# A change to a kernel

A Trainium2 kernel in Tile. Each change is traced through the code before it is run; then its result is given, and at the end why.

## The inputs

From the reference program:

~~~python
D_MODEL = 1024
BATCH = 1
SEQ = 256
DEPTH = 1
HEAD_DIM = 64
N_HEADS_A = 8
N_KV_A = 2
GQA_GROUP = N_HEADS_A // N_KV_A
N_HEADS_B = 8
WIDTH_A = N_HEADS_A * HEAD_DIM
WIDTH_B = N_HEADS_B * HEAD_DIM
KV_WIDTH_A = N_KV_A * HEAD_DIM
IN_WIDTH = WIDTH_A + 2 * KV_WIDTH_A + 3 * WIDTH_B
D_FF = 2816
CONV_WIDTH = 3
GRID_W = 64
ROPE_THETA = 10000.0
ROPE_AXIS_DIM = HEAD_DIM // 2
Q_BLOCK = 128
DIL_BLOCK = 64
DILATED_PATTERNS = ((128, 1), (512, 4), (2048, 16))
NORM_EPS = 1e-6
NEG_INF = -1e30
DEPTH_2 = 2
CTX_LEN = 256
ATT_HEADS = 8
ATT_HEAD_DIM = 64
ATT_QK_DIM = ATT_HEADS * 2 * ATT_HEAD_DIM
ATT_V_DIM = ATT_HEADS * 2 * ATT_HEAD_DIM
ROPE_BASE = 10000.0
ROPE_PAIRS = ATT_HEAD_DIM // 4
SSD_D_INNER = 2 * D_MODEL
SSD_HEAD_DIM = 64
SSD_HEADS = SSD_D_INNER // SSD_HEAD_DIM
SSD_GROUPS = 8
SSD_STATE = 128
SSD_CONV = 5
SSD_CHUNK = 128
SSD_CONV_DIM = SSD_D_INNER + 2 * SSD_GROUPS * SSD_STATE
D_FF_2 = 4 * D_MODEL
N_BRANCH = 2
N_MOD = 6
_drawn_inputs = setup_inputs
def setup_inputs(seed=0):
    out = dict(first_inputs(seed))
    for name, value in second_inputs(seed + 1).items():
        if name != "x":
            out[name + "_2"] = value
    return out
def setup_inputs(seed=0):
    import zlib
    import numpy as np
    out = dict(_drawn_inputs(seed))
    spreads = {}
    factors = {'conv_b': 4.52,
     'norm_mix_g_2': 4.553,
     'conv_b_2': 8.0,
     'ssd_d_2': 8.0,
     'ssd_norm_g_2': 7.683,
     'lambda_q1_2': 4.79,
     'lambda_k1_2': 8.0,
     'lambda_q2_2': 8.0,
     'lambda_k2_2': 8.0,
     'attn_subln_g_2': 8.0}
    for name, (base, spread) in spreads.items():
        noise = np.random.default_rng([zlib.crc32(name.encode()), seed]).standard_normal(out[name].shape)
        drawn = base * np.exp(spread * noise) if base else spread * noise
        out[name] = __import__('jax').numpy.asarray(drawn.astype(out[name].dtype))
    for name, factor in factors.items():
        out[name] = (out[name] * factor).astype(out[name].dtype)
    return out
~~~

## The kernel

This version passes the check below. Parts that the changes do not touch are left out, as marked.

~~~python
import math
from contextlib import ExitStack
from itertools import islice
import numpy as np
import concourse.bacc as bacc
import concourse.bass as bass
import concourse.tile as tile
from concourse import mybir
from concourse.bass_utils import run_bass_kernel_spmd
F32 = mybir.dt.float32
F32R = mybir.dt.float32r
I32 = mybir.dt.int32
# ... lines 13 to 18 left out
P = 128
SEGS = (slice(256, 512), slice(0, 256))
EPS = 1e-6
ADD, SUB, MUL, MIN, MAX = ALU.add, ALU.subtract, ALU.mult, ALU.min, ALU.max
# ... lines 23 to 45 left out
def bmid(ap, n):
    p, w = ap.shape
    return ap.rearrange("p (o w) -> p o w", o=1).broadcast_to([p, n, w])
def blast(ap, n):
    p, w = ap.shape
# ... lines 51 to 56 stand in the diff
    ([("ga", 0), ("ga", 1), ("ga", 2), ("ga", 3), ("gs", 0)],
     [[("ao", 0)], [("ao", 1)], [("ao", 2)], [("ao", 3)], [("gs", 1)], [], [("gs", 2)], [("gs", 3)]]),
)
class Stream:
    def __init__(self, gen, carry=False):
        self.gen, self.credit, self.carry = gen, 0, carry
    def run(self, columns):
        self.credit = columns + (self.credit if self.carry else 0)
        while self.credit > 0:
            n = next(self.gen, None)
            if n is None:
                break
            self.credit -= n
class Build:
    def __init__(self, tc, aps, es, stop=None):
        self.tc, self.nc, self.a, self.es, self.stop = tc, tc.nc, aps, es, stop
        self.pin = False
    def pool(self, name, bufs=1, space=None, reuse=None, side=None):
        kw = {} if side is None else {"side": side}
        if space is not None:
            kw["space"] = space
        if reuse:
            kw["reuse_waits"] = reuse
        return self.tc.tile_pool(name=name, bufs=bufs, **kw)
    def wload(self, src, nk=8, cols=256):
        nc = self.nc
        raw = self.wraw.tile([P, 8, 256], F32, tag="raw", name="raw")
        nc.sync.dma_start(raw[:, :nk, :cols], src)
        w = []
        for c in range(0, cols, 128):
            hi = self.whl.tile([P, 8, 128], F32R, tag="whi", name="whi")
            lo = self.whl.tile([P, 8, 128], F32R, tag="wlo", name="wlo")
            r = raw[:, :nk, c:c + 128]
            h = hi[:, :nk, :]
            nc.scalar.copy(h, r)
            nc.vector.tensor_tensor(out=lo[:, :nk, :], in0=r, in1=h.bitcast(F32), op=SUB)
            w.append((hi, lo))
        return w
    def wloadB(self, src, pool, bufs):
        nc = self.nc
        raw = self.wraw.tile([P, 8, 256], F32, tag="raw", name="raw")
# ... lines 98 to 105 left out
    def mmA_g(self, out, w, m, x, tok, nk=8, k0=0, start=True, stop=True):
        whi, wlo = w[m]
        xhi, xlo = x
        for k in range(nk):
            a, b = whi[:, k, :], wlo[:, k, :]
            xh, xl = xhi(k0 + k, tok), xlo(k0 + k, tok)
            self.mmul(out, a, xh, start=start and k == 0, stop=False)
            self.mmul(out, a, xl, start=False, stop=False)
            self.mmul(out, b, xh, start=False, stop=stop and k == nk - 1)
            yield 3 * (tok.stop - tok.start)
# ... lines 116 to 127 left out
        for _ in self.mm2_g(*args, **kw):
            pass
    def mmA(self, *args, **kw):
        for _ in self.mmA_g(*args, **kw):
            pass
    def mmH_g(self, out, w, m, x, segs, **kw):
        for t in segs:
            yield from self.mmA_g(out[:, t], w, m, x, t, **kw)
    def mmH(self, *args, **kw):
        for _ in self.mmH_g(*args, **kw):
            pass
    def mmB_g(self, out, w, x, tok, ks=range(8), start=True):
        whi, wlo = w
# ... lines 141 to 149 left out
        for _ in self.mmB_g(*args, **kw):
# ... lines 151 to 164 left out
        for _ in range(3):
# ... lines 166 to 169 left out
    def fnorm(self, src, kts, n, dim, pool):
        nc = self.nc
        acc = pool.tile([P, n], F32, tag="sqa", name="sqa")
        for i, k in enumerate(kts):
            if i == 0:
                nc.scalar.activation(out=acc, in_=src(k), func=AF.Square)
            else:
                sq = pool.tile([P, n], F32, tag="sq", name="sq", bufs=2)
                nc.scalar.activation(out=sq, in_=src(k), func=AF.Square)
                nc.vector.tensor_tensor(out=acc, in0=acc, in1=sq, op=ADD)
        return self.rstd([acc], n, dim, pool)
    def rstd(self, accs, n, dim, pool, between=None):
        nc = self.nc
        nt = n // P
        ps = self.psC.tile([P, 512], F32, tag="C", name="psn")
        for t in range(nt):
            for i, acc in enumerate(accs):
                self.mmul(ps[:, t:t + 1], acc[:, t * P:(t + 1) * P], self.one1[:, :1], start=i == 0, stop=i == len(accs) - 1,
                          skip_group_check=True)
        v = pool.tile([P, nt], F32, tag=f"nv{nt}", name="nv")
        nc.vector.tensor_scalar(out=v, in0=ps[:, :nt], scalar1=1.0 / dim, scalar2=EPS, op0=MUL, op1=ADD)
        ti = pool.tile([P, nt], F32, tag=f"nti{nt}", name="nti")
        y = pool.tile([P, nt], F32, tag=f"nty{nt}", name="nty")
        nc.vector.tensor_scalar(out=ti.bitcast(I32), in0=v.bitcast(I32), scalar1=1, scalar2=None,
                                op0=ALU.arith_shift_right)
        nc.vector.tensor_scalar(out=y.bitcast(I32), in0=ti.bitcast(I32), scalar1=-1.0,
                                scalar2=float(0x5F3759DF), op0=MUL, op1=ADD)
        for c in (-3.0, -12.0, -768.0):
            for t in range(nt):
                o = slice(t, t + 1)
                nc.vector.tensor_scalar(out=ti[:, o], in0=y[:, o], scalar1=y[:, o], scalar2=v[:, o], op0=MUL, op1=MUL)
            for t in range(nt):
                o = slice(t, t + 1)
                nc.vector.scalar_tensor_tensor(out=y[:, o], in0=ti[:, o], scalar=c, in1=y[:, o], op0=ADD, op1=MUL)
        dg = pool.tile([P, n], F32, tag=f"ndg{nt}", name="ndg")
        pr = self.psC.tile([P, 512], F32, tag="C", name="psr")
        if between:
            between()
        for t in range(nt):
            o = slice(t * P, (t + 1) * P)
            self.last = nc.vector.tensor_scalar(out=dg[:, o], in0=self.con("ident"), scalar1=y[:, t:t + 1], scalar2=-1.0 / 8192,
                                                op0=MUL, op1=MUL).ins
            self.mmul(pr[:, o], self.one1, dg[:, o], start=True, stop=True)
        return pr[:, :n]
    def vec(self, k, i=0, n=None):
        o = VEC_O[k] + i
        return self.vecs[:, o:o + (VEC_W[k] if n is None else n)]
# ... lines 217 to 219 left out
    def con(self, k):
        o = CON_O[k]
        return self.cons[:, o:o + CON_W[k]]
    def setup(self):
        nc, a, es = self.nc, self.a, self.es
        cp = self.cp = es.enter_context(self.pool("const"))
        self.wraw = es.enter_context(self.pool("wraw", 3))
        self.hp = es.enter_context(self.pool("hp"))
        self.dr = es.enter_context(self.pool("dr", space=DRAM))
        self.mm = es.enter_context(self.pool("mm", 3, space=PSUM))
        self.psA = es.enter_context(self.pool("psA", 2, space=PSUM))
        self.psB = es.enter_context(self.pool("psB", 1, space=PSUM))
        self.psC = es.enter_context(self.pool("psC", 1, space=PSUM))
        self.psD = es.enter_context(self.pool("psD", 1, space=PSUM))
        self.cons = cp.tile([P, CON_N], F32, name="cons")
        self.vecs = cp.tile([P, VEC_N], F32, name="vecs")
        self.one1 = cp.tile([P, P], F32, name="one1")
        nc.vector.memset(self.one1, 1.0)
    def hview(self, hi, lo):
        return (lambda k, t: hi[:, k, t], lambda k, t: lo[:, k, t])
    def transpose(self, out, in_):
        n = in_.shape[0]
        i = self.nc.tensor.transpose(out, in_, self.con("ident")[:n, :n])
        if self.pin:
            self.tc.keep_in_program_order(i)
    def mmul(self, *args, **kw):
        i = self.nc.tensor.matmul(*args, **kw)
        if self.pin:
            self.tc.keep_in_program_order(i)
    def ada_start(self, wk):
        nc, a, cp = self.nc, self.a, self.cp
# ... lines 251 to 262 left out
        self.mod = [cp.tile([P, 48, 2], F32, name=f"mod{l}") for l in range(2)]
    def ada(self, l, j, pool):
        for _ in self.ada_g(l, j, pool, (self.psD, "D")):
# ... lines 266 to 269 left out
        raw = pool.tile([P, 8, 256], F32, tag="araw", name="araw", bufs=2)
# ... lines 271 to 275 left out
        ps = psum[0].tile([P, 512], F32, tag=psum[1], name="psada")
# ... lines 277 to 298 left out
    def modcoef(self, l, which, g, col):
        nc = self.nc
        t = self.cp.tile([P, 8], F32, tag=f"A{which}{col}", name="Acoef")
        nc.vector.scalar_tensor_tensor(out=t, in0=self.mod[l][:, which * 8:which * 8 + 8, col], scalar=1.0,
                                       in1=g, op0=ADD, op1=MUL)
        return t
    def block1(self, xl, xc):
        nc, a = self.nc, self.a
        S = 256
        tk = slice(0, S)
        self.pin = True
# ... lines 310 to 317 left out
            raw = self.wraw.tile([P, 8, 256], F32, tag="raw", name="raw")
# ... lines 319 to 324 left out
            pskv = self.mm.tile([P, 512], F32, tag="mm", name="pskv")
# ... lines 326 to 342 left out
                    sq = wa.tile([P, S], F32, tag="sq", name="sq", bufs=2)
# ... lines 344 to 361 left out
                gs = wa.tile([P, 2, 64], F32, name="gs" + nm)
# ... lines 363 to 370 left out
            qT = {nm: wa.tile([P, n, S], F32, name="T" + nm) for nm, n in (("qa", 4), ("qb", 4), ("kb", 4), ("ka", 2))}
# ... lines 372 to 402 left out
                ps = self.mm.tile([P, 512], F32, tag="mm", name="psqk")
# ... lines 404 to 410 left out
                pt = self.mm.tile([P, 512], F32, tag="mm", name="ptq")
# ... lines 412 to 464 left out
                ps = self.psA.tile([P, 512], F32, tag="A", name="pss")
# ... lines 466 to 485 left out
                pt = self.psB.tile([P, 512], F32, tag="B", name="ptp")
# ... lines 487 to 538 left out
                    pso[c] = self.mm.tile([P, 512], F32, tag="mm", name="psx")
# ... lines 540 to 587 left out
            self.whl = self.es.enter_context(self.pool("whl", 4, reuse="tile"))
# ... lines 589 to 605 left out
                    ps = self.mm.tile([P, 512], F32, tag="mm", name="psx")
                    for m in range(2):
                        if c == 3 and m == 1:
                            ps1 = self.mm.tile([P, 512], F32, tag="mm", name="psx")
# ... lines 610 to 630 left out
            def between():
                for _ in ad:
                    pass
# ... lines 634 to 638 left out
        with ExitStack() as es:
            wk = es.enter_context(self.pool("ffn", reuse="tile"))
# ... lines 641 to 643 left out
            hx = self.hview(hhi, hlo)
# ... lines 645 to 652 left out
            for m in range(22):
                w = self.wload(a["w_up"][m]) if m > 1 else ups[m]
                ps = self.mm.tile([P, 512], F32, tag="mm", name="psu")
# ... lines 656 to 662 left out
                for i, u in enumerate(us):
                    ci = 2 * m + i
                    y = wk.tile([P, S], F32, tag=f"cy{i}", name="cy", bufs=4)
                    nc.scalar.activation(out=y, in_=u, func=AF.Identity, scale=self.v1("cw", 44 + ci, 1),
                                         bias=self.v1("cb", ci, 1))
# ... lines 668 to 671 left out
                    ys.append(y)
# ... lines 673 to 675 left out
                if m in (4, 9, 14, 19):
                    self.ada(0, NADA + 1 + m // 5, wk)
# ... lines 678 to 683 stand in the diff
                    w = self.wload(a["w_down"][c, :, k0:k0 + nk, :], nk=nk)
                    for m in range(2):
# ... lines 686 to 694 stand in the diff
        xa = wk.tile([P, 8, n], F32, tag="araw", name="xa", bufs=2)
        r = self.fnorm(lambda k: x[:, k, :], range(8), n, 1024, wk)
        for k in range(8):
            nc.vector.tensor_scalar(out=xa[:, k, :], in0=x[:, k, :], scalar1=A[:, k:k + 1], scalar2=None, op0=MUL)
        for k in range(8):
            t, h = xa[:, k, :], hi[:, k, t0:t0 + n]
            nc.vector.tensor_tensor(out=t, in0=t, in1=r, op=MUL)
            nc.scalar.activation(out=h, in_=t, func=AF.Identity, bias=B(k))
            nc.vector.scalar_tensor_tensor(out=lo[:, k, t0:t0 + n], in0=t, scalar=B(k), in1=h.bitcast(F32), op0=ADD, op1=SUB)
# ... lines 704 to 773 stand in the diff
        att = []
        with ExitStack() as es:
            wk = es.enter_context(self.pool("att", reuse="tile"))
# ... lines 777 to 801 left out
            lat, ctx = slice(0, 256), slice(256, 512)
            def v_g(p, t2s):
# ... lines 804 to 806 left out
                for t2 in t2s:
                    ps = self.mm.tile([P, 512], F32, tag="mm", name="psv2")
                    for t in range(2):
                        tt = 2 * t2 + t
# ... lines 811 to 817 stand in the diff
                def put_k(src, t):
                    for c in range(2):
                        for o in (c, 1 - c):
                            nc.scalar.copy(khh[c][half(o), t], src[half(c)])
                        nc.vector.tensor_tensor(out=klo[half(c), t], in0=src[half(c)], in1=khh[c][half(c), t].bitcast(F32), op=SUB)
                def put_q(src, t):
                    for c in range(2):
# ... lines 825 to 832 stand in the diff
                ps = self.mm.tile([P, 512], F32, tag="mm", name="psq2")
                yield from self.mmA_g(ps[:, :NQ], w, 0, hx, slice(0, NQ))
                qr = rope(ps[:, lat])
                if not lat_only:
                    put_q(ps[:, ctx], ctx)
                put_q(qr, lat)
# ... lines 839 to 849 left out
            def scores(h, us):
# ... lines 851 to 858 left out
                for c in range(2):
                    ps = self.psA.tile([P, 512], F32, tag="A", name="pss2")
# ... lines 861 to 868 left out
                    for i, u in enumerate(us):
                        nc.scalar.activation(out=pt_[:, i * kw:(i + 1) * kw], in_=ps[:, i * kw:(i + 1) * kw], func=AF.Exp,
                                             scale=0.125, bias=mx[:, i:i + 1], accum_out=sm[:, c, u:u + 1])
# ... lines 872 to 882 left out
                pb = self.psB.tile([P, 512], F32, tag="B", name="ptp2")
# ... lines 884 to 912 left out
            def headout(h, o2):
                pb = self.psD.tile([P, 512], F32, tag="D", name="pto2")
                for u in range(nu):
                    self.transpose(pb[:, u * 128:(u + 1) * 128], o2[:, u, :])
                if not lat_only or h % 2 == 0:
                    head["o"] = (self.op.tile([P, 512], F32R, tag="op", name="ahi"), self.op.tile([P, 512], F32R, tag="op", name="alo"))
                ohi, olo = head["o"]
                o = slice((h % 2) * 256, (h % 2) * 256 + 256) if lat_only else slice(0, 512)
                ahi, alo = ohi[:, o], olo[:, o]
# ... lines 922 to 932 stand in the diff
            n, prs, pts, done = len(units), {}, {}, None
            for i in range(n + 2):
                if i < n:
                    h, us = units[i]
# ... lines 937 to 942 stand in the diff
                    done = None
                if i > 1:
# ... lines 945 to 948 left out
                bg.run(step)
                if 0 < i <= n:
                    pts[i - 1] = turn(prs.pop(i - 1))
                bg.run(step)
# ... lines 953 to 959 stand in the diff
        tq = slice(0, NQ)
        ax = (lambda k, t: att[k][0][:, t], lambda k, t: att[k][1][:, t])
        ths = []
        if saved:
            for m in range(2 * NQ // 512):
                th = wk.tile([P, 512], F32, tag="th", name="th", bufs=2)
                nc.sync.dma_start(self.cols(th, NQ), self.rows(self.t2d, c, m, NQ))
                ths.append(th)
# ... lines 968 to 973 left out
                ps = self.mm.tile([P, 512], F32, tag="mm", name="psao")
# ... lines 975 to 981 left out
    def cols(self, t, NQ):
        return t.rearrange("p (o t) -> p o t", t=NQ)
    def gate_g(self, l, g, hx, NQ, c, wk, tags, ths, dst):
        nc = self.nc
        tq = slice(0, NQ)
# ... lines 987 to 990 left out
                ps = self.mm.tile([P, 512], F32, tag="mm", name="ps" + g)
# ... lines 992 to 998 left out
    def fill_g(self, l, jobs, hx, att, NQ, wk, tags=("th", "th")):
# ... lines 1000 to 1004 left out
    def ssd(self, l, hx, NQ, att):
        nc, a = self.nc, self.a
        lat_only = NQ == 256
        tq = slice(0, NQ)
# ... lines 1009 to 1011 left out
        with ExitStack() as es:
# ... lines 1013 to 1034 left out
                ps = self.mm.tile([P, 512], F32, tag="mm", name="psB")
                yield from self.mmA_g(ps, w, 0, hx, slice(0, 512))
                conv(ps, 512, 16 + g, BT)
                ps = self.mm.tile([P, 512], F32, tag="mm", name="psC")
# ... lines 1039 to 1044 left out
                    ps = self.mm.tile([P, 512], F32, tag="mm", name="psxs")
# ... lines 1046 to 1054 left out
                        ps = self.mm.tile([P, 512], F32, tag="mm", name="psz")
# ... lines 1056 to 1062 left out
            for _ in front_g(0):
                pass
            def products(g, us):
                if g < 7:
                    yield from front_g(g + 1)
                yield from z_g(g, us)
                yield from self.fill_g(l, PLAN[l][1][g], hx, att, NQ, wk)
                if g == 7:
# ... lines 1071 to 1077 stand in the diff
                bg = Stream(products(g, us))
                total = 48 * NQ + (24 * (1536 + NQ) if g < 7 else 0) + 48 * NQ * sum(2 if j == "o" else 1 for j, _ in PLAN[l][1][g])
                if g == 7:
# ... lines 1081 to 1083 left out
                bg.run(step)
                pb = self.psB.tile([P, 512], F32, tag="B", name="ptB")
# ... lines 1086 to 1101 left out
                    pb = self.psB.tile([P, 512], F32, tag="B", name="ptx")
# ... lines 1103 to 1120 left out
                        ps = self.psD.tile([P, 512], F32, tag="D", name="psst")
# ... lines 1122 to 1161 left out
                        py_[0] = self.psA.tile([P, 512], F32, tag="A", name="psy").rearrange("p (j t) -> p j t", j=2)
# ... lines 1163 to 1245 left out
            self.pso = [self.mm.tile([P, 512], F32, tag="mm", name="psso") for _ in range(NQ // 256)]
        outs = [self.pso[m * NQ // 512][:, m * NQ % 512:m * NQ % 512 + NQ] for m in range(2)]
        yx = (lambda k, t: ys[k][0][:, t], lambda k, t: ys[k][1][:, t])
        yield from self.mm2_g(outs, w, yx, slice(0, NQ), k0=8 * kh, start=i == 0, stop=i == 1)
# ... lines 1250 to 1254 left out
    def merge_mlp(self, l, hx, ys, NQ, xsrc, es_x, es_op):
        nc, a = self.nc, self.a
        last = l == 1
        tq = slice(0, NQ)
        cols = range(NQ // 256)
        lat, ctx = slice(0, 256), slice(256, 512)
        xp = es_x.enter_context(self.pool(f"x{l + 1}", reuse="tile", side="right"))
        ea = ExitStack()
        ar = ea.enter_context(self.pool("ar", reuse="tile", side="right"))
# ... lines 1264 to 1272 stand in the diff
                for kt in range(8):
                    t = wk.tile([P, 512], F32, tag="yr", name="yr", bufs=3)
                    nc.sync.dma_start(t, self.yd[kt])
# ... lines 1276 to 1278 left out
            xs = []
            for c in range(4):
                th = thg[:, 2 * c:2 * c + 2, :]
                t2 = [wk.tile([P, 512], F32, tag="t2", name="t2", bufs=3) for _ in range(NQ // 256)]
# ... lines 1283 to 1310 left out
            for k in range(8):
                mh = self.op.tile([P, 512], F32R, tag="op", name="mh")
                ml = self.op.tile([P, 512], F32R, tag="op", name="ml")
                self.split(mh[:, tq], ml[:, tq], thg[:, k, :])
                ms.append((mh, ml))
            mx = (lambda k, t: ms[k][0][:, t], lambda k, t: ms[k][1][:, t])
            m2 = self.cp.tile([P, 8, 2], F32, tag="m2", name="m2")
            nc.vector.tensor_scalar(out=m2, in0=self.mod[l][:, 16:24, :], scalar1=0.5, scalar2=None, op0=MUL)
            h = self.new_h()
            A = [self.modcoef(l, 4, self.vec(f"nmlp{l}"), col) for col in cols]
            B = lambda col, k, n=1: self.mod[l][:, 24 + k:24 + k + n, col]
# ... lines 1322 to 1327 stand in the diff
                t = slice(256 * col, 256 * col + 256)
                ps = self.mm.tile([P, 512], F32, tag="mm", name="pso")
                yield from self.mm2_g([ps[:, :256], ps[:, 256:]], w2[c], mx, t)
                x2 = xs[col][:, 2 * c:2 * c + 2, :]
                for m in range(2):
# ... lines 1333 to 1369 stand in the diff
                nc.vector.tensor_tensor(out=h[1][:, :, 256:258], in0=blast(B(0, 0, 8), 2), in1=h[0][:, :, 256:258].bitcast(F32), op=SUB)
                for c in range(4):
                    run(o2_g(c, 0))
            else:
                for job in ((0, 1), (0, 0), (1, 1), (1, 0), (2, 1), (3, 1)):
# ... lines 1375 to 1383 stand in the diff
            wk = es.enter_context(self.pool("mlp", reuse="tile"))
            hx = self.hview(*h)
            hid = {}
# ... lines 1387 to 1391 left out
            def up1(c, t, w):
                ps = self.mm.tile([P, 512], F32, tag="mm", name="psm1")
                self.mm2([ps[:, :256], ps[:, 256:]], w, hx, t)
                u = wk.tile([P, 512], F32, tag="rl", name="rl", bufs=2)
                nc.scalar.activation(out=u, in_=ps, func=AF.Relu)
                nc.vector.tensor_tensor(out=u, in0=u, in1=u, op=MUL)
                for m in range(2):
                    hidden(2 * c + m, t, u[:, m * 256:m * 256 + 256])
            def lift(c, m, ps):
                u = wk.tile([P, 256], F32, tag="rl", name="rl", bufs=2)
# ... lines 1402 to 1411 left out
                        ps = self.mm.tile([P, 512], F32, tag="mm", name="psm1")
# ... lines 1413 to 1417 left out
                            u = wk.tile([P, NQ], F32, tag="rl", name="rl", bufs=2)
# ... lines 1419 to 1424 left out
            def down(q, toks):
                for c in range(4):
                    w = self.wload(a["w_m2"][l, c, q])
                    for m in range(2):
                        k = 2 * c + m
                        ps = self.mm.tile([P, 512], F32, tag="mm", name="psm2")
                        self.mmA(ps[:, toks], w, m, dx, toks, k0=8 * q)
                        for col in cols:
                            t = slice(col * 256, (col + 1) * 256)
                            if t.start >= toks.start and t.stop <= toks.stop:
# ... lines 1435 to 1447 stand in the diff
                    for m in range(2):
                        lift(c, m, pss[c][m])
# ... lines 1450 to 1457 stand in the diff
                run(ad)
            self.pin = False
            up(range(2, 4))
# ... lines 1461 to 1481 stand in the diff
            d = self.dr.tile([P, 8, 256], F32, tag=f"xd{l}{col}", name=f"xd{l}{col}")
# ... lines 1483 to 1494 stand in the diff
        nc, a = self.nc, self.a
        self.setup()
        ex = ExitStack()
        xp = ex.enter_context(self.pool("x0", side="right"))
        xl = xp.tile([P, 8, 256], F32, name="xl")
# ... lines 1500 to 1523 stand in the diff
    row = lambda v: np.broadcast_to(np.asarray(v, np.float32).reshape(1, -1), (P, np.asarray(v).size))
    out = np.zeros((P, VEC_N), np.float32)
# ... lines 1526 to 1564 left out
    ar = (tok // 64).astype(np.float32)[:, None] * inv
    ac = (tok % 64).astype(np.float32)[:, None] * inv
# ... lines 1567 to 1589 left out
def wtile(w, cols=256):
# ... lines 1591 to 1599 left out
    cols = np.concatenate([64 * np.arange(10)[:, None] + ROPE1, np.arange(640, 2304).reshape(-1, 64)])
# ... lines 1601 to 1609 left out
    q, k, v, z, xs, B, C, dt, ga, gs = (w[:, :, a:b] for a, b in (
        (0, 1024), (1024, 2048), (2048, 3072), (3072, 5120), (5120, 7168), (7168, 8192), (8192, 9216),
        (9216, 9280), (9280, 10304), (10304, 11328)))
    pair = lambda x, y: np.stack([x.reshape(1024, 8, 128), y.reshape(1024, 8, 128)], 2).reshape(1024, 2048)
    d["w_qk"] = L(lambda l: wtile(pair(q[l], k[l])))
# ... lines 1615 to 1618 left out
    d["w_dt"] = L(lambda l: wtile(np.concatenate([dt[l], np.zeros((1024, 64), np.float32)], 1), 128)[0])
# ... lines 1620 to 1639 left out
~~~

## The check

Each version is built for the chip and then run in the instruction-level simulator with its race detector on. The run must end, and the outputs must be finite and agree with the reference within bounds. A version can fail by a data race, a semaphore race, a deadlock, NaN or inf, wrong values, a read of memory that it has not written, or a refusal by the build. The simulator fills memory that was never written with NaN and refuses most reads of bytes that still belong to an earlier tile. Tile gives a tile its slot at its first write; tiles of one tag take their slots in the order in which the code first writes them, while other ready work may be reordered; a deadlock over slots is found when the kernel is built. The race detector takes semaphore waits and drains, with what follows from them, as order. Queue order serves between TensorE's matmuls and transposes, except in the row-tile case below; on another engine it does not order a compute instruction's write after an earlier compute instruction's read, whatever the distance. It also counts as data races, when nothing orders them, two engines on one PSUM bank and 32-partition quadrant, reads included; two matmuls from different row tiles of one tiling mode into one bank and quadrant; and two Pool instructions in which different Q7 cores both read or both write the same 16 partitions, the cores being counted from each operand's start partition. A wait on an engine's compute instruction covers its earlier compute instructions. Most reads of SBUF or PSUM bytes last written under another tensor's name are refused, padding included.

## Change 1, to the kernel above

~~~diff
--- before.py
+++ after.py
@@ -51,6 +51,7 @@
     return ap.rearrange("p (w o) -> p w o", o=1).broadcast_to([p, w, n])
 ROPE1 = np.arange(64).reshape(2, 2, 16).transpose(1, 0, 2).reshape(-1)
 B1_STEP = [7] * 12 + [3.2] * 6
+DT_STEP = (1, 4, 5, 6)
 NADA = 4
 PLAN = (
     ([("gs", 0), ("gs", 1), ("gs", 2)], [[("o", 0)], [("o", 1)], [("o", 2)], [("o", 3)], [], [], [], [("gs", 3)]]),
@@ -678,6 +679,8 @@
             gx = self.hview(ghi, glo)
             h0 = self.new_h()
             self.mix_h(0, xc, 1, wk, h0)
+            accs, A = [], self.modcoef(0, 1, self.vec("nmix0"), 0)
+            xa = wk.tile([P, 8, 256], F32, tag="araw", name="xa", bufs=2)
             for c in range(4):
                 ps = [self.mm.tile([P, 512], F32, tag="mm", name=f"psd{m}") for m in range(2)]
                 for k0, nk in ((0, 8), (8, 8), (16, 6)):
@@ -686,9 +689,11 @@
                         self.mmA(ps[m][:, :S], w, m, gx, tk, nk=nk, k0=k0, start=k0 == 0, stop=k0 == 16)
                 for m in range(2):
                     nc.vector.tensor_tensor(out=xl[:, 2 * c + m, :], in0=ps[m][:, :S], in1=xl[:, 2 * c + m, :], op=ADD)
+                self.settle(xl[:, 2 * c:2 * c + 2, :], c, accs, lambda c: wk.tile([P, 512], F32, tag="sq" + "0113"[c], name="sqx"), xa, A)
                 if c < 3:
                     self.ada(0, NADA + 5 + c, wk)
-        return h0
+            first = self.lead(0, h0, accs, xa)
+        return h0, first
     def modulated(self, wk, x, t0, A, B, hi, lo):
         nc = self.nc
         n = 256
@@ -704,70 +709,112 @@
     def mix_h(self, l, x, col, wk, h):
         A = self.modcoef(l, 1, self.vec(f"nmix{l}"), col)
         self.modulated(wk, x, 256 * col, A, lambda k: self.mod[l][:, k, col:col + 1], *h)
+    def settle(self, x2, c, accs, tile, xa=None, A=None):
+        nc = self.nc
+        sq = tile(c).rearrange("p (m t) -> p m t", m=2)
+        nc.scalar.activation(out=sq, in_=x2, func=AF.Square)
+        if c in (1, 2):
+            nc.vector.tensor_tensor(out=accs[0], in0=accs[0], in1=sq, op=ADD)
+        else:
+            accs.append(sq)
+        for m in range(2 if xa is not None else 0):
+            k = 2 * c + m
+            nc.vector.tensor_scalar(out=xa[:, k, :], in0=x2[:, m], scalar1=A[:, k:k + 1], scalar2=None, op0=MUL)
+    def norm(self, accs, between=None):
+        return self.rstd([s[:, m] for s in accs for m in range(2)], 256, 1024, self.cp, between)
+    def apply(self, xa, r, B, h, t0):
+        nc = self.nc
+        for k in range(8):
+            t, o = xa[:, k, :], slice(t0, t0 + 256)
+            hh = h[0][:, k, o]
+            nc.vector.tensor_tensor(out=t, in0=t, in1=r, op=MUL)
+            nc.scalar.activation(out=hh, in_=t, func=AF.Identity, bias=B(k))
+            nc.vector.scalar_tensor_tensor(out=h[1][:, k, o], in0=t, scalar=B(k), in1=hh.bitcast(F32), op0=ADD, op1=SUB)
+    def run_g(self, g, n=99):
+        for _ in islice(g, n):
+            pass
+    def lead(self, l, h, accs, xa):
+        self.pin = True
+        hx = self.hview(*h)
+        lat, ctx = SEGS[1], SEGS[0]
+        wd = self.wload(self.a["w_dt"][l], cols=128)
+        wq = self.wload(self.a["w_qk"][l, 0])
+        pd = self.mm.tile([P, 512], F32, tag="mm", name="psdt")
+        pk = self.mm.tile([P, 512], F32, tag="mm", name="psk2")
+        part = lambda t: (self.mmA_g(pd[:, t], wd, 0, hx, t), self.mmA_g(pk[:, t], wq, 1, hx, t))
+        gd, gk = part(ctx)
+        def between():
+            self.run_g(gd)
+            self.run_g(gk, 5)
+        r = self.norm(accs, between)
+        self.apply(xa, r, lambda k: self.mod[l][:, k, 0:1], h, 0)
+        self.run_g(gk)
+        for _ in zip(*part(lat)):
+            pass
+        return pd, pk, wq
     def new_h(self):
         return (self.hp.tile([P, 8, 512], F32R, tag="hhi", name="hhi"), self.hp.tile([P, 8, 512], F32R, tag="hlo", name="hlo"))
-    def dt_part(self, l, hx, lat_only):
-        nc, a = self.nc, self.a
-        with ExitStack() as es:
-            wk = es.enter_context(self.pool("dtw", reuse="tile"))
-            w = self.wload(a["w_dt"][l], cols=128)
-            ps = self.mm.tile([P, 512], F32, tag="mm", name="psdt")
-            self.mmH(ps, w, 0, hx, SEGS)
-            T = lambda n: wk.tile([64, 512], F32, name=n)
-            v, e, w1, q, dtT = T("dv"), T("de"), T("dw"), T("dq"), T("dtT")
-            nc.scalar.activation(out=v, in_=ps[:64], func=AF.Identity, bias=self.vec(f"dtb{l}")[:64])
-            nc.vector.scalar_tensor_tensor(out=e, in0=v, scalar=-1.0, in1=v, op0=MUL, op1=MAX)
-            nc.scalar.activation(out=e, in_=e, func=AF.Exp, scale=-1.0)
-            nc.vector.tensor_scalar(out=w1, in0=e, scalar1=2.0, scalar2=None, op0=ADD)
-            nc.vector.reciprocal(out=w1, in_=w1)
-            nc.vector.tensor_tensor(out=e, in0=e, in1=w1, op=MUL)
-            nc.vector.tensor_tensor(out=w1, in0=e, in1=e, op=MUL)
-            nc.vector.tensor_scalar(out=q, in0=w1, scalar1=1.0 / 19, scalar2=None, op0=MUL)
-            for j in (17, 15, 13, 11, 9, 7, 5, 3):
-                nc.vector.scalar_tensor_tensor(out=q, in0=q, scalar=1.0 / j, in1=w1, op0=ADD, op1=MUL)
-            nc.vector.scalar_tensor_tensor(out=q, in0=q, scalar=1.0, in1=e, op0=ADD, op1=MUL)
-            nc.vector.tensor_scalar(out=v, in0=v, scalar1=0.0, scalar2=None, op0=MAX)
-            nc.vector.scalar_tensor_tensor(out=dtT, in0=q, scalar=2.0, in1=v, op0=MUL, op1=ADD)
-            an = wk.tile([64, 1], F32, name="an")
-            nc.scalar.activation(out=an, in_=self.vec(f"alog{l}")[:64], func=AF.Exp)
-            nc.vector.tensor_scalar(out=an, in0=an, scalar1=-1.0, scalar2=None, op0=MUL)
-            daT = e
-            nc.vector.tensor_scalar(out=daT, in0=dtT, scalar1=an, scalar2=None, op0=MUL)
-            cp = self.cp
-            R4 = lambda n: cp.tile([P, 4, 64], F32, tag=n, name=n)
-            self.dt_tok, self.dk, self.dec, self.cs_tok = R4("dttok"), R4("dk"), R4("dec"), R4("cstok")
-            da_tok = wk.tile([P, 4, 64], F32, name="datok")
-            pt = self.psB.tile([P, 512], F32, tag="B", name="ptdt")
-            for c in range(4):
-                self.transpose(pt[:, c * 64:(c + 1) * 64], dtT[:, c * 128:(c + 1) * 128])
-            for c in range(4):
-                self.transpose(pt[:, 256 + c * 64:256 + (c + 1) * 64], daT[:, c * 128:(c + 1) * 128])
-            nc.vector.tensor_copy(self.dt_tok, pt[:, :256].rearrange("p (c h) -> p c h", c=4))
-            nc.vector.tensor_copy(da_tok, pt[:, 256:].rearrange("p (c h) -> p c h", c=4))
-            pc = self.psD.tile([P, 512], F32, tag="D", name="pscs")
-            for c in range(4):
-                for d, m in enumerate(("mf", "mb")):
-                    self.mmul(pc[32 * d:32 * d + 32, c * 128:(c + 1) * 128], da_tok[:, c, 32 * d:32 * d + 32],
-                                     self.con(m), start=True, stop=True, skip_group_check=True)
-            csT = wk.tile([64, 4, 128], F32, name="csT")
-            nc.vector.tensor_copy(csT, pc[:64].rearrange("p (c l) -> p c l", c=4))
-            self.csd = self.dr.tile([4, 64, 128], F32, tag=f"csd{l}", name=f"csd{l}")
-            nc.sync.dma_start(self.csd.rearrange("c h l -> h c l"), csT)
-            pt = self.psB.tile([P, 512], F32, tag="B", name="ptcs")
-            for c in range(4):
-                self.transpose(pt[:, c * 64:(c + 1) * 64], csT[:, c, :])
-            nc.vector.tensor_copy(self.cs_tok, pt[:, :256].rearrange("p (c h) -> p c h", c=4))
-            pd = self.psD.tile([P, 512], F32, tag="D", name="psdec")
-            self.mmul(pd[:, :256], self.one1, da_tok.rearrange("p c h -> p (c h)"), start=True, stop=True)
-            p3 = pd[:, :256].rearrange("p (c h) -> p c h", c=4)
-            nc.scalar.activation(out=self.dec, in_=p3, func=AF.Exp)
-            nc.vector.tensor_tensor(out=self.dk, in0=p3, in1=self.cs_tok, op=SUB)
-            nc.scalar.activation(out=self.dk, in_=self.dk, func=AF.Exp)
-            nc.vector.tensor_tensor(out=self.dk, in0=self.dk, in1=self.dt_tok, op=MUL)
-            if lat_only:
-                for c, o, h in ((2, 3, slice(0, 32)), (3, 2, slice(32, 64))):
-                    nc.vector.tensor_tensor(out=self.dk[:, c, h], in0=self.dk[:, c, h], in1=self.dec[:, o, h], op=MUL)
-    def attention(self, l, hx, NQ):
+    def dt_g(self, l, ps, lat_only):
+        nc = self.nc
+        T = lambda n: self.op.tile([P, 512], F32R, tag="op", name=n).bitcast(F32)[:64]
+        v, e, w1, q, dtT = T("dv"), T("de"), T("dw"), T("dq"), T("dtT")
+        nc.scalar.activation(out=v, in_=ps[:64], func=AF.Identity, bias=self.vec(f"dtb{l}")[:64])
+        yield
+        nc.vector.scalar_tensor_tensor(out=e, in0=v, scalar=-1.0, in1=v, op0=MUL, op1=MAX)
+        nc.scalar.activation(out=e, in_=e, func=AF.Exp, scale=-1.0)
+        nc.vector.tensor_scalar(out=w1, in0=e, scalar1=2.0, scalar2=None, op0=ADD)
+        nc.vector.reciprocal(out=w1, in_=w1)
+        nc.vector.tensor_tensor(out=e, in0=e, in1=w1, op=MUL)
+        nc.vector.tensor_tensor(out=w1, in0=e, in1=e, op=MUL)
+        nc.vector.tensor_scalar(out=q, in0=w1, scalar1=1.0 / 19, scalar2=None, op0=MUL)
+        for j in (17, 15, 13, 11, 9, 7, 5, 3):
+            nc.vector.scalar_tensor_tensor(out=q, in0=q, scalar=1.0 / j, in1=w1, op0=ADD, op1=MUL)
+        nc.vector.scalar_tensor_tensor(out=q, in0=q, scalar=1.0, in1=e, op0=ADD, op1=MUL)
+        nc.vector.tensor_scalar(out=v, in0=v, scalar1=0.0, scalar2=None, op0=MAX)
+        nc.vector.scalar_tensor_tensor(out=dtT, in0=q, scalar=2.0, in1=v, op0=MUL, op1=ADD)
+        an = self.cp.tile([64, 1], F32, tag="an", name="an")
+        nc.scalar.activation(out=an, in_=self.vec(f"alog{l}")[:64], func=AF.Exp)
+        nc.vector.tensor_scalar(out=an, in0=an, scalar1=-1.0, scalar2=None, op0=MUL)
+        daT = e
+        nc.vector.tensor_scalar(out=daT, in0=dtT, scalar1=an, scalar2=None, op0=MUL)
+        cp = self.cp
+        R4 = lambda n: cp.tile([P, 4, 64], F32, tag=n, name=n)
+        self.dt_tok, self.dk, self.dec, self.cs_tok = R4("dttok"), R4("dk"), R4("dec"), R4("cstok")
+        da_tok = self.op.tile([P, 512], F32R, tag="op", name="datok").bitcast(F32)[:, :256].rearrange("p (c h) -> p c h", c=4)
+        yield
+        pt = self.psB.tile([P, 512], F32, tag="B", name="ptdt")
+        for c in range(4):
+            self.transpose(pt[:, c * 64:(c + 1) * 64], dtT[:, c * 128:(c + 1) * 128])
+        for c in range(4):
+            self.transpose(pt[:, 256 + c * 64:256 + (c + 1) * 64], daT[:, c * 128:(c + 1) * 128])
+        nc.vector.tensor_copy(self.dt_tok, pt[:, :256].rearrange("p (c h) -> p c h", c=4))
+        nc.vector.tensor_copy(da_tok, pt[:, 256:].rearrange("p (c h) -> p c h", c=4))
+        yield
+        pc = self.psD.tile([P, 512], F32, tag="D", name="pscs")
+        for c in range(4):
+            for d, m in enumerate(("mf", "mb")):
+                self.mmul(pc[32 * d:32 * d + 32, c * 128:(c + 1) * 128], da_tok[:, c, 32 * d:32 * d + 32],
+                                 self.con(m), start=True, stop=True, skip_group_check=True)
+        csT = T("csT").rearrange("p (c l) -> p c l", c=4)
+        nc.vector.tensor_copy(csT, pc[:64].rearrange("p (c l) -> p c l", c=4))
+        self.csd = self.dr.tile([4, 64, 128], F32, tag=f"csd{l}", name=f"csd{l}")
+        nc.sync.dma_start(self.csd.rearrange("c h l -> h c l"), csT)
+        yield
+        pt = self.psB.tile([P, 512], F32, tag="B", name="ptcs")
+        for c in range(4):
+            self.transpose(pt[:, c * 64:(c + 1) * 64], csT[:, c, :])
+        nc.vector.tensor_copy(self.cs_tok, pt[:, :256].rearrange("p (c h) -> p c h", c=4))
+        pd = self.psD.tile([P, 512], F32, tag="D", name="psdec")
+        self.mmul(pd[:, :256], self.one1, da_tok.rearrange("p c h -> p (c h)"), start=True, stop=True)
+        p3 = pd[:, :256].rearrange("p (c h) -> p c h", c=4)
+        nc.scalar.activation(out=self.dec, in_=p3, func=AF.Exp)
+        nc.vector.tensor_tensor(out=self.dk, in0=p3, in1=self.cs_tok, op=SUB)
+        nc.scalar.activation(out=self.dk, in_=self.dk, func=AF.Exp)
+        nc.vector.tensor_tensor(out=self.dk, in0=self.dk, in1=self.dt_tok, op=MUL)
+        if lat_only:
+            for c, o, h in ((2, 3, slice(0, 32)), (3, 2, slice(32, 64))):
+                nc.vector.tensor_tensor(out=self.dk[:, c, h], in0=self.dk[:, c, h], in1=self.dec[:, o, h], op=MUL)
+    def attention(self, l, hx, NQ, psd, psk, wq):
         nc, a = self.nc, self.a
         lat_only = NQ == 256
         lam_init = 0.8 - 0.6 * math.exp(-0.3 * l)
@@ -811,7 +858,7 @@
                         yield from self.mmB_g(ps[:, t * 256:(t + 1) * 256], w, hx, slice(tt * 128, (tt + 1) * 128))
                     nc.scalar.copy(V[:, 2 * t2:2 * t2 + 2, :], ps.rearrange("p (a b) -> p a b", a=2))
             def qk_g(h):
-                w = self.wload(a["w_qk"][l, h])
+                w = self.wload(a["w_qk"][l, h]) if h else wq
                 khh = [wk.tile([P, 512], F32R, tag=f"khh{c}", name="khh", bufs=2) for c in range(2)]
                 klo = wk.tile([P, 512], F32R, tag="klo", name="klo", bufs=2)
                 qhl = [wk.tile([P, NQ], F32R, tag=f"qhl{c}", name="qhl", bufs=2) for c in range(2)]
@@ -825,8 +872,11 @@
                         nc.scalar.copy(qhl[c][half(c), t], src[half(c)])
                         nc.vector.tensor_tensor(out=qhl[c][half(1 - c), t], in0=src[half(c)],
                                                 in1=qhl[c][half(c), t].bitcast(F32), op=SUB)
-                ps = self.mm.tile([P, 512], F32, tag="mm", name="psk2")
-                yield from self.mmH_g(ps, w, 1, hx, SEGS if h == 0 else (slice(0, 512),))
+                if h:
+                    ps = self.mm.tile([P, 512], F32, tag="mm", name="psk2")
+                    yield from self.mmA_g(ps, w, 1, hx, slice(0, 512))
+                else:
+                    ps = psk
                 kr = rope(ps[:, lat])
                 put_k(ps[:, ctx], ctx)
                 put_k(kr, lat)
@@ -922,11 +972,12 @@
                 nc.scalar.activation(out=ahi, in_=pb[:, :NQ], func=AF.Identity, scale=gsub)
                 nc.vector.scalar_tensor_tensor(out=alo, in0=pb[:, :NQ], scalar=gsub, in1=ahi.bitcast(F32), op0=MUL, op1=SUB)
                 att.append((ahi, alo))
+            dt = self.dt_g(l, psd, lat_only)
+            next(dt)
             for _ in qk_g(0):
                 pass
             for _ in v_g(0, (1, 0)):
                 pass
-            self.pin = True
             bg = Stream(products())
             step = (24 * 512 * 2 + 24 * NQ) / (3 * len(groups))
             units = [(h, us) for h in range(8) for us in groups]
@@ -937,6 +988,8 @@
                     while h not in qk:
                         bg.run(256)
                     prs[i] = scores(h, us)
+                if i in DT_STEP:
+                    next(dt, None)
                 bg.run(step)
                 if done is not None:
                     headout(*done)
@@ -953,7 +1006,6 @@
             bg.run(2 * step)
             headout(*done)
             bg.run(1e9)
-            self.pin = False
         return att
     def att_out_g(self, l, hx, att, NQ, c, wk, saved):
         nc, a = self.nc, self.a
@@ -1071,7 +1123,6 @@
                     self.so = self.so_g(l, ys, NQ, 0, 0)
                     for _ in range(6):
                         yield next(self.so)
-            self.pin = True
             nch = 2 if lat_only else 4
             for g in range(8):
                 us = []
@@ -1264,9 +1315,7 @@
         with ExitStack() as es:
             wk = es.enter_context(self.pool("mg", reuse="tile"))
             thg = wk.tile([P, 8, NQ], F32, name="thg")
-            def run(g, n=99):
-                for _ in islice(g, n):
-                    pass
+            run = self.run_g
             if self.yd is not None:
                 yh = self.hp.tile([P, 8, 512], F32R, tag="hhi", name="yh")
                 yl = self.hp.tile([P, 8, 512], F32R, tag="hlo", name="yl")
@@ -1322,6 +1371,12 @@
             w2 = {}
             accs = {col: [] for col in cols}
             xa = [None if last else ar.tile([P, 8, 256], F32, tag="araw", name="xa", bufs=2) for _ in cols]
+            def sqt(c, col):
+                if c == 0:
+                    return (wk if col else ar).tile([P, 512], F32, tag="yr" if col else "sqf", name="sqf", bufs=3 if col else 1)
+                if c < 3 or col:
+                    return wk.tile([P, 512], F32, tag="t2", name="sqt", bufs=3)
+                return ar.tile([P, 512], F32, tag="sql", name="sql")
             def o2_g(c, col):
                 if c not in w2:
                     w2[c] = self.wload(a["w_o2"][l, c])
@@ -1333,37 +1388,13 @@
                     k = 2 * c + m
                     nc.vector.scalar_tensor_tensor(out=x2[:, m], in0=ps[:, m * 256:m * 256 + 256], scalar=m2[:, k, col:col + 1],
                                                    in1=x2[:, m], op0=MUL, op1=ADD)
-                ac = accs[col]
-                if c == 0:
-                    sq = (wk if col else ar).tile([P, 512], F32, tag="yr" if col else "sqf", name="sqf", bufs=3 if col else 1)
-                elif c < 3 or col:
-                    sq = wk.tile([P, 512], F32, tag="t2", name="sqt", bufs=3)
-                else:
-                    sq = ar.tile([P, 512], F32, tag="sql", name="sql")
-                sq = sq.rearrange("p (m t) -> p m t", m=2)
-                nc.scalar.activation(out=sq, in_=x2, func=AF.Square)
-                if c in (1, 2):
-                    nc.vector.tensor_tensor(out=ac[0], in0=ac[0], in1=sq, op=ADD)
-                else:
-                    ac.append(sq)
-                for m in range(2):
+                self.settle(x2, c, accs[col], lambda c: sqt(c, col), xa[col], A[col])
+                for m in range(2 if last else 0):
                     k = 2 * c + m
-                    if last:
-                        hh = h[0][:, k, :256]
-                        nc.scalar.activation(out=hh, in_=x2[:, m], func=AF.Identity, scale=A[0][:, k:k + 1])
-                        nc.vector.scalar_tensor_tensor(out=h[1][:, k, :256], in0=x2[:, m], scalar=A[0][:, k:k + 1],
-                                                       in1=hh.bitcast(F32), op0=MUL, op1=SUB)
-                    else:
-                        nc.vector.tensor_scalar(out=xa[col][:, k, :], in0=x2[:, m], scalar1=A[col][:, k:k + 1], scalar2=None, op0=MUL)
-            def norm(col, between):
-                return self.rstd([s[:, m] for s in accs[col] for m in range(2)], 256, 1024, self.cp, between)
-            def apply(col, r):
-                for k in range(8):
-                    t, o = xa[col][:, k, :], slice(256 * col, 256 * col + 256)
-                    hh = h[0][:, k, o]
-                    nc.vector.tensor_tensor(out=t, in0=t, in1=r, op=MUL)
-                    nc.scalar.activation(out=hh, in_=t, func=AF.Identity, bias=B(col, k))
-                    nc.vector.scalar_tensor_tensor(out=h[1][:, k, o], in0=t, scalar=B(col, k), in1=hh.bitcast(F32), op0=ADD, op1=SUB)
+                    hh = h[0][:, k, :256]
+                    nc.scalar.activation(out=hh, in_=x2[:, m], func=AF.Identity, scale=A[0][:, k:k + 1])
+                    nc.vector.scalar_tensor_tensor(out=h[1][:, k, :256], in0=x2[:, m], scalar=A[0][:, k:k + 1],
+                                                   in1=hh.bitcast(F32), op0=MUL, op1=SUB)
             w1 = []
             if last:
                 nc.vector.tensor_copy(h[0][:, :, 256:258], blast(B(0, 0, 8), 2))
@@ -1375,9 +1406,9 @@
                     run(o2_g(*job))
                 g = o2_g(2, 0)
                 run(g, 4)
-                r = norm(1, lambda: run(g))
+                r = self.norm(accs[1], lambda: run(g))
                 w1 = [self.wload(a["w_m1"][l, 0])]
-                apply(1, r)
+                self.apply(xa[1], r, lambda k: B(1, k), h, 256)
                 run(o2_g(3, 0))
         es_op.close()
         with ExitStack() as es:
@@ -1435,13 +1466,20 @@
                                 nc.vector.scalar_tensor_tensor(
                                     out=xs[col][:, k, :], in0=ps[:, t], scalar=self.mod[l][:, 40 + k, col:col + 1],
                                     in1=xs[col][:, k, :], op0=MUL, op1=ADD)
+                    if q == 3 and toks.start == 0:
+                        self.settle(xs[0][:, 2 * c:2 * c + 2, :], c, sums, sq3, xo, Ao)
+            def sq3(c):
+                if c in (0, 3):
+                    return ar.tile([P, 512], F32, tag="sqf" if c == 0 else "sql", name="sq3")
+                return wk.tile([P, 512], F32, tag="rl", name="sq3", bufs=2)
+            sums = []
             w1 += [self.wload(a["w_m1"][l, c]) for c in range(len(w1), 2)]
             if last:
                 pss = [[self.mm.tile([P, 512], F32, tag="mm", name="psm1") for m in range(2)],
                        [self.psA.tile([P, 512], F32, tag="A", name="psm1") for m in range(2)]]
                 gs = [self.mm2_g([p[:, :258] for p in pss[c]], w1[c], hx, slice(0, 258)) for c in range(2)]
                 run(gs[0])
-                r = norm(0, lambda: run(gs[1]))
+                r = self.norm(accs[0], lambda: run(gs[1]))
                 rs = wk.tile([P, 256], F32, name="rs")
                 nc.scalar.copy(rs, r)
                 for c in range(2):
@@ -1450,8 +1488,8 @@
             else:
                 up1(0, ctx, w1[0])
                 ad = self.ada_g(1, 0, ar, (self.psD, "D"), raws=[self.ada_load1(1, 0, ar)])
-                r = norm(0, lambda: up1(1, ctx, w1[1]))
-                apply(0, r)
+                r = self.norm(accs[0], lambda: up1(1, ctx, w1[1]))
+                self.apply(xa[0], r, lambda k: B(0, k), h, 0)
                 run(ad, 2)
                 up1(0, lat, w1[0])
                 up1(1, lat, w1[1])
@@ -1461,21 +1499,27 @@
             for q in range(1, 4):
                 up(range(4 * q, 4 * q + 4))
                 down(q - 1, tq)
+            if not last:
+                down(3, ctx)
+                h = self.new_h()
+                self.mix_h(1, xs[1], 1, ar, h)
+            Ao = self.vec("fin") if last else self.modcoef(1, 1, self.vec("nmix1"), 0)
+            xo = ar.tile([P, 8, 256], F32, tag="araw", name="xo", bufs=1 if last else 2)
+            down(3, lat)
             if last:
-                down(3, tq)
-                ea.close()
-                return xs, None
-            down(3, ctx)
-            h = self.new_h()
-            self.mix_h(1, xs[1], 1, ar, h)
-            down(3, lat)
+                r = self.norm(sums)
+                for q in range(4):
+                    o = xo[:, 2 * q:2 * q + 2, :]
+                    nc.vector.tensor_tensor(out=o, in0=o, in1=bmid(r, 2), op=MUL)
+                    nc.sync.dma_start(a["out"][:, 2 * q:2 * q + 2, :], o)
+                first = None
+            else:
+                first = self.lead(1, h, sums, xo)
             ea.close()
-        return xs, h
-    def layer(self, l, xs, h, es_x, es_new):
+        return xs, h, first
+    def layer(self, l, xs, h, first, es_x, es_new):
         nc = self.nc
         NQ = 512 if l == 0 else 256
-        with ExitStack() as es:
-            self.mix_h(l, xs[0], 0, es.enter_context(self.pool("ph", reuse="tile")), h)
         hx = self.hview(*h)
         xsrc = []
         for col in range(NQ // 256):
@@ -1483,12 +1527,11 @@
             nc.sync.dma_start(d, xs[col])
             xsrc.append(d)
         es_x.close()
-        self.dt_part(l, hx, NQ == 256)
         eo = ExitStack()
         self.op = eo.enter_context(self.pool("op", 16, reuse="tile"))
         self.t2d = self.dr.tile([8, P, NQ], F32, tag=f"t2d{l}", name=f"t2d{l}")
         self.gsd = self.dr.tile([8, P, NQ], F32, tag=f"gsd{l}", name=f"gsd{l}")
-        att = self.attention(l, hx, NQ)
+        att = self.attention(l, hx, NQ, *first)
         ys = self.ssd(l, hx, NQ, att)
         return self.merge_mlp(l, hx, ys, NQ, xsrc, es_new, eo)
     def run(self):
@@ -1500,24 +1543,16 @@
         self.vb1 = xp.tile([P, B1_N], F32, name="vb1")
         nc.scalar.dma_start(self.vb1, a["vb1"])
         xc = xp.tile([P, 8, 256], F32, name="xc")
-        h = self.block1(xl, xc)
+        h, first = self.block1(xl, xc)
         ex1 = ExitStack()
-        xs, h = self.layer(0, [xl, xc], h, ex, ex1)
+        xs, h, first = self.layer(0, [xl, xc], h, first, ex, ex1)
         if self.stop == "l0":
             nc.sync.dma_start(a["out"], xs[0])
             nc.sync.dma_start(a["outc"], xs[1])
             ex1.close()
             return
         ex2 = ExitStack()
-        xs, _ = self.layer(1, xs, h, ex1, ex2)
-        with ExitStack() as es:
-            wk = es.enter_context(self.pool("fin", reuse="tile"))
-            r = self.fnorm(lambda k: xs[0][:, k, :], range(8), 256, 1024, wk)
-            o = wk.tile([P, 8, 256], F32, name="o")
-            for k in range(8):
-                nc.vector.scalar_tensor_tensor(out=o[:, k, :], in0=xs[0][:, k, :], scalar=self.vec("fin", k, 1), in1=r,
-                                               op0=MUL, op1=MUL)
-                nc.sync.dma_start(a["out"][:, k, :], o[:, k, :])
+        self.layer(1, xs, h, first, ex1, ex2)
         ex2.close()
 def pack_vecs(i):
     t = lambda v: np.asarray(v, np.float32).reshape(-1, P).T
~~~

### Trace

**1. The diff in order.**
- `DT_STEP = (1, 4, 5, 6)`: new schedule constant.
- `block1`: `settle` per down column; tags `sq0`, `sq1`, `sq3` (2 KiB each) and one `araw` tile, in `ffn`; then `lead`; returns `h0, first`.
- New `settle`, `norm`, `apply`, `run_g`, `lead`: two `mm` banks (`psdt`, `psk2`), `psC`, two weight loads.
- `dt_part` becomes the generator `dt_g`; temporaries move from `dtw` to `op` slots; `an` goes to `cp`.
- `attention` takes `psd, psk, wq`; head 0 skips its load and k matmuls; pin switches go there and in `ssd`.
- `merge_mlp`: helpers shared; `down(3, lat)` settles; the final norm moves in, with `xo`; layer 0 ends in `lead`.
- `layer`, `run`: the lat `mix_h` and the `fin` pool go.

**2. `settle` in `block1`.** c=0 writes `sq0` and appends it. c=1 and c=2 square into `sq1` and add into `accs[0]`. c=3 appends `sq3`. `"0113"[c]` names exactly these, so `sq0` is never overwritten while it sums; the second `sq1` waits for the first add, being a new tile of a one-slot tag. `norm` makes four [P,256] accumulators, and `rstd` does 4 × 2 matmuls into columns 0 and 1 of `psn`, each group closed before the next starts. `xl[:, 2c:2c+2, :]` is read after both adds of that c.

**3. Does the long-lived `xa` starve `araw`?** The tag has 2 slots. The `xa` of `mix_h(0, xc, 1)` ends before the new one needs to share with more than one tile. The new `xa` is held from c=0 until `apply`, so the `ada` raws of c=0,1,2 pass through one slot. The body of `ada_g` is left out. The older layer code already ran `ada_load1(1, 0, ar)` while `xa[0]` held the other slot, though the rest of that generator ran after `apply(0)`. One matmul reads one stationary and one moving operand, so a raw can be consumed and released before the next load. No printed line requires two at once.

**4. `lead` groups.** `gd` gives 8 steps and finishes `pd[:, 256:512]`. `run_g(gk, 5)` takes k=0..4 of `pk[:, 256:512]`; `islice` leaves the generator alive. Does anything clear `pk`'s bits while it is open? Matmuls between are to `psC`, in another bank. `run_g(gk)` finishes k=5..7 before `part(lat)` starts in the same bank. The new `first_mm` clears bits and not data, as the Trainium skill's PSUM page has it, so ctx sums stay. In `zip`, each pair has yielded 8 times when the first ends; the yield follows the three matmuls, so the eighth k of `pk` is issued.

**5. Are the ctx columns written before the early matmuls?** In `block1`, `self.mix_h(0, xc, 1, wk, h0)` writes 256:512; in `merge_mlp`, `self.mix_h(1, xs[1], 1, ar, h)` does. `apply(..., h, 0)` writes 0:256 before `part(lat)`. Closed.

**6. Weight and `mm` slots.** `whi`/`wlo` have 4 slots: `wd` takes 1, `wq` 2. Attention uses `wq[1]` in `lead` and `wq[0]` in `qk_g(0)`, before any later `wload` needs them back. `mm` has 3 slots: `pd`, `pk` held, one spare. `next(dt)` reads `pd` through `out=v, in_=ps[:64]` and frees it before q's tile is wanted; the k rope reads and those of `put_k(ps[:, ctx], ctx)` then free `pk`.

**7. `dt_g` steps.** First `next`: v. i=1: the chain up to `daT` and the R4 tiles. i=4: transposes and copies. i=5: `pc`, `csT`, DMA. i=6: the rest, with `next(dt, None)` swallowing the end. With 8 heads and at least one group, the loop runs to n+1 ≥ 9, so i=6 happens. `ssd` starts later, so `dk`, `dec`, `cs_tok` and `csd` are written first.

**8. Can `op` run out?** Layer 0 attention keeps 8 × 2 = 16 tiles, equal to all 16 slots. `dt_g` takes seven: v, e, w1, q, dtT, datok, csT. v, w1, q end at i=1; dtT and e at i=4; datok and csT at i=6. Only the earliest heads have tiles by then, at most a handful. The last head comes after all seven are released. Layer 1 keeps 8. No cycle.

**9. Names and types of the `op` views.** Each temporary is written and read through one F32 view of 64 partitions; datok through `[:, :256]` on all 128. The matmuls see F32 with F32 (`one1`, `mf`, `mb`). `dk` takes only one PSUM input, `p3`. All starts are partition 0.

**10. `psB` and `psD` interleaving.** At i=4 and 6 `pt` takes B between `turn` calls; at 5 and 6 `pc` and `pd` take D before `headout`. Each is evacuated by instructions earlier in the code than the next tile of its tag, so pinned TensorE order agrees with slot order.

**11. Pin.** `lead` sets it; it stays through `attention`, `ssd` and the merge until the printed `self.pin = False`. The newly pinned `qk_g(0)`, `v_g(0)` and `front_g(0)` keep program order, which adds no backward edge.

**12. `down(3, lat)`.** Of the q=3 calls `toks.start == 0` holds for lat only; q=0..2 skip it, so `sums`, `xo`, `Ao` exist when read. `sqf`, `sql` of `ar` are free after `norm(accs[0])`; c=1,2 use `rl`, two slots of 2 KiB. In the last layer lat equals `tq`. There `xo` is x times `vec("fin")`, times `bmid(r, 2)` from PSUM, then DMA of two columns × four: all 8 covered. `modcoef(1, 1, nmix1, 0)` has tag `A10`, apart from `A11`.

**13. Space.** `ffn` grows 6 KiB; the last `ar` grows 8 KiB, and `rl` by 2 KiB, in a half-width layer. The totals cannot be formed from the printed lines. Attention loses the `dtw` pool.

**14. Weighing.** No printed line leads to a fault. The riskiest new access is the use of `op` slots by `dt_g` beside 16 attention tiles; the last segment at i=6 closes it. Unseen space in `ffn` and the single remaining `araw` slot are the residual doubts. The forecast is a pass.

Verdict before the run: it passes the check (chance of passing: 82 in 100).

### Result

The version passed the check.

## Why change 1 passed

A near version deadlocked:

~~~text
DeadlockException: Deadlock detected!
Tile an_16123 (needed by I-16124, InstActivation from kernel.py::776) is waiting for a slot of tag 'an' (without tag= or offset=, a tile's tag is its name) of pool 'const' (bufs=1); all of that tag's slots are held by an_4888.
Tile sqx_4380 (needed by I-4381, InstActivation from kernel.py::715) is waiting for a slot of tag 'sq0' of pool 'ffn' (bufs=1); all of that tag's slots are held by sqx_3778.
Tile whi_4792 (needed by I-4794, InstTensorCopy from kernel.py::92) is waiting for a slot of tag 'whi' (without tag= or offset=, a tile's tag is its name) of pool 'whl' (bufs=4); all of that tag's slots are held by whi_4386, whi_4392, whi_4396, whi_4788.
[cut]
~~~

From that version to this one:

~~~diff
--- before.py
+++ after.py
@@ -690,5 +690,5 @@
                 for m in range(2):
                     nc.vector.tensor_tensor(out=xl[:, 2 * c + m, :], in0=ps[m][:, :S], in1=xl[:, 2 * c + m, :], op=ADD)
-                self.settle(xl[:, 2 * c:2 * c + 2, :], c, accs, lambda c: wk.tile([P, 512], F32, tag=f"sq{c % 3}", name="sqx"), xa, A)
+                self.settle(xl[:, 2 * c:2 * c + 2, :], c, accs, lambda c: wk.tile([P, 512], F32, tag="sq" + "0113"[c], name="sqx"), xa, A)
                 if c < 3:
                     self.ada(0, NADA + 5 + c, wk)
@@ -1474,5 +1474,4 @@
                 return wk.tile([P, 512], F32, tag="rl", name="sq3", bufs=2)
             sums = []
-            Ao = self.vec("fin") if last else self.modcoef(1, 1, self.vec("nmix1"), 0)
             w1 += [self.wload(a["w_m1"][l, c]) for c in range(len(w1), 2)]
             if last:
@@ -1505,4 +1504,5 @@
                 h = self.new_h()
                 self.mix_h(1, xs[1], 1, ar, h)
+            Ao = self.vec("fin") if last else self.modcoef(1, 1, self.vec("nmix1"), 0)
             xo = ar.tile([P, 8, 256], F32, tag="araw", name="xo", bufs=1 if last else 2)
             down(3, lat)
~~~

The place that could most easily have broken is the choice of slots for the squares in `block1`. `settle` appends the tile of c=0 as `accs[0]`, adds c=1 and c=2 into it, and appends that of c=3 as `accs[1]`. Both live until the matmuls of `rstd`, called from `lead` after the loop. Pool `ffn` has bufs=1 and these tiles pass no `bufs=` of their own, so here they need two tags. `"sq" + "0113"[c]` gives `sq0`, `sq1`, `sq1`, `sq3`. Only `sq1` is reused, and its first tile ends at the add of c=1.

The near version used `f"sq{c % 3}"`, which gives `sq0` to c=0 and again to c=3. The message names this: `sqx_4380`, needed by the activation in `settle`, waits for tag `sq0`, held by `sqx_3778`. The holder's last reader is the norm, placed after `lead`'s weight loads and needing the c=3 square too. The lines on `whi` and `an` are likely consequences: those loads and the layers come later. The list is cut, so that part is not shown in full.

The second hunk moves `Ao` from before the `ada_g(1, 0, ...)` work to just before `xo`. In the near version its `modcoef` reads `self.mod[1]` ahead of that work. The printed part of the message names no tile of tag `A10`, so it does not tie this hunk to the deadlock, and the run does not test it alone.

The deciding rule, one slot held until its last reader, comes from the code's bufs=1 and the message. The near version is stopped at build time, so nothing of it reaches a chip.

The trace in hindsight. Step 2 decided it: it read `"0113"[c]` correctly and closed the overwrite of `sq0`. It spoke of overwriting; the near version shows the actual failure is a wait for the slot.

Step 9 is false in "All starts are partition 0": `pc[32 * d:32 * d + 32, ...]` starts at partition 32 for d=1, an allowed column tile.

Step 13 is wrong in "Attention loses the `dtw` pool": `dt_part` opened and closed that pool before `attention` was called, so attention never held it.

Recounted and right: 8 norm matmuls, five `dt_g` segments, seven `op` temporaries, 16 attention tiles in layer 0 and 8 in layer 1.

Step 3 rested on the left-out body of `ada_g`, and step 13 on totals not formed. The pass settles both doubts for the build and simulator. Step 11's "adds no backward edge" was asserted rather than traced; the pass settles that too.

To carry over. When per-column partial sums are kept for one norm after a loop, list for each iteration the tag its tile takes and its last reader, and check that no tile in a one-slot tag is still needed by a reader that also needs a later tile of that tag.
